# A change to a kernel

A Trainium2 kernel in Tile. Each change is traced through the code before it is run; then its result is given, and at the end why.

## The inputs

From the reference program:

~~~python
D_MODEL = 1024
BATCH = 1
SEQ = 256
DEPTH = 2
GRID_W = 64
CTX_LEN = 256
BLOCK_Q = 128
RET_CHUNK = 128
ROPE_THETA = 10000.0
EPS = 1e-6
RET_HEADS = 8
RET_HEAD_DIM = 64
GQA_HEADS = 8
GQA_KV_HEADS = 2
GQA_HEAD_DIM = 64
GQA_GROUP = GQA_HEADS // GQA_KV_HEADS
MLA_HEADS = 8
MLA_Q_RANK = 384
MLA_KV_RANK = 256
MLA_NOPE = 64
MLA_ROPE = 32
MLA_V = 64
FFN_DIM = 2816
N_EXPERTS = 8
TOP_K = 2
EXPERT_DIM = 3584
RET_W = RET_HEADS * RET_HEAD_DIM
GQA_QW = GQA_HEADS * GQA_HEAD_DIM
GQA_KW = GQA_KV_HEADS * GQA_HEAD_DIM
L0_WIDTHS = (RET_W, RET_W, RET_W, RET_W, GQA_QW, GQA_KW, GQA_KW)
L0_IN = sum(L0_WIDTHS)
L0_SPLITS = tuple(int(v) for v in np.cumsum(L0_WIDTHS)[:-1])
L1_WIDTHS = (MLA_Q_RANK, MLA_KV_RANK, MLA_ROPE)
L1_IN = sum(L1_WIDTHS)
L1_SPLITS = tuple(int(v) for v in np.cumsum(L1_WIDTHS)[:-1])
kernel_name = "hybrid_retention_gqa_mla_moe_dit"
~~~

The reference program's inputs, by name, type and shape:

~~~text
x: float32 [1, 256, 1024]
c: float32 [1, 1024]
ctx: float32 [1, 256, 1024]
c_ctx: float32 [1024]
l0_ada_w: float32 [1024, 6144]
l0_ada_b: float32 [6144]
l0_norm1_g: float32 [1024]
l0_norm2_g: float32 [1024]
l0_w_in: float32 [1024, 2816]
l0_ret_log_decay: float32 [2, 8]
l0_q_norm_g: float32 [64]
l0_k_norm_g: float32 [64]
l0_w_out: float32 [1024, 1024]
l0_ffn_w1: float32 [1024, 2816]
l0_ffn_w3: float32 [1024, 2816]
l0_ffn_w2: float32 [2816, 1024]
l1_ada_w: float32 [1024, 6144]
l1_ada_b: float32 [6144]
l1_norm1_g: float32 [1024]
l1_norm2_g: float32 [1024]
l1_w_in: float32 [1024, 672]
l1_q_lora_g: float32 [384]
l1_kv_lora_g: float32 [256]
l1_w_uq: float32 [384, 768]
l1_w_ukv: float32 [256, 1024]
l1_q_nope_g: float32 [64]
l1_q_rope_g: float32 [32]
l1_k_nope_g: float32 [64]
l1_k_rope_g: float32 [32]
l1_w_out: float32 [512, 1024]
l1_router: float32 [1024, 8]
l1_exp_w1: float32 [8, 1024, 3584]
l1_exp_w3: float32 [8, 1024, 3584]
l1_exp_w2: float32 [8, 3584, 1024]
~~~

## The kernel

This version passes the check below. Parts that the changes do not touch are left out, as marked.

~~~python
from contextlib import ExitStack
import concourse.bass as bass
import concourse.tile as tile
from concourse import mybir
from concourse.masks import make_identity
from concourse._compat import with_exitstack
F32 = mybir.dt.float32
F32R = mybir.dt.float32r
I32 = mybir.dt.int32
AF = mybir.ActivationFunctionType
ALU = mybir.AluOpType
AX = mybir.AxisListType
PSUM = bass.MemoryType.PSUM
P = 128
D = 1024
KD = D // P
# ... lines 17 to 40 left out
def hybrid_kernel(ctx: ExitStack, tc: tile.TileContext, i, out):
    nc = tc.nc
    ACT, DVE, PE = nc.scalar, nc.vector, nc.tensor
    const = ctx.enter_context(tc.tile_pool(name="const", bufs=1))
    res = ctx.enter_context(tc.tile_pool(name="res", bufs=1))
    small = ctx.enter_context(tc.tile_pool(name="small", bufs=2))
    modp = ctx.enter_context(tc.tile_pool(name="modp", bufs=1))
    units = ctx.enter_context(tc.tile_pool(name="units", bufs=2))
    psp = ctx.enter_context(tc.tile_pool(name="psp", bufs=1, space=PSUM))
    cnt = [0]
    def nm(s):
        cnt[0] += 1
        return f"{s}_{cnt[0]}"
    def psum(tag):
        return psp.tile([P, 512], F32, tag=tag, bufs=BANKS[tag], name=nm("ps"))
# ... lines 56 to 59 left out
    UR = (units, "uraw", 2)
    rings = {"raw": [UR] * 2, "H": [(units, "uH", 2)] * 2, "L": [(units, "uL", 2)] * 2}
    ringpos = {"raw": 0, "H": 0, "L": 0}
    def ring_tile(kind):
        pool, tag, n = rings[kind][ringpos[kind] % len(rings[kind])]
        ringpos[kind] += 1
        return pool.tile([P, 2048], F32 if kind == "raw" else F32R, tag=tag, bufs=n, name=nm(tag))
    def load_unit(src, shape):
        n = shape[0] * shape[1]
        t = ring_tile("raw")
# ... lines 70 to 77 left out
    def split_unit(src, shape):
        n = shape[0] * shape[1]
        raw = load_unit(src, shape)
        H, L = ring_tile("H"), ring_tile("L")
        split_to(H[:, :n], L[:, :n], raw[:, :n])
# ... lines 83 to 168 left out
    def load_res(tag, src):
        t = res.tile([P, 2, D], F32, tag=tag, name=nm(tag))
        nc.sync.dma_start(t, rows_view(src))
        return t
    class Ada:
        def __init__(self, layer, r, tag="ada"):
            self.w, b, self.r, self.k = i[f"l{layer}_ada_w"], i[f"l{layer}_ada_b"], r, 0
            self.bt = modp.tile([P, 512], F32, tag="adab", name=nm("adab"))
# ... lines 177 to 183 left out
        def step(self, n=1):
            for _ in range(n):
                if self.k == KD:
                    return
                raw = self.load(self.k)
                for j in range(4):
                    PE.matmul(self.ps[32 * j:32 * j + 32, :], sil[:, self.k, :], raw[:, 512 * j:512 * j + 512],
# ... lines 191 to 208 left out
    def mod_scale(psT, j0, gname, name):
        t = const.tile([P, KD, 2], F32, tag=name, name=name)
        g0 = vpos[gname]
        for jj in range(2):
            c = 32 * (j0 + jj)
            g = vecT[:, g0 + 4 * jj:g0 + 4 * jj + 4]
# ... lines 215 to 217 left out
    def gate_rows(row, j0, s, pool, tag, bufs=1):
        g = pool.tile([P, D], F32, tag=tag, bufs=bufs, name=nm(tag))
# ... lines 220 to 225 left out
    def add_gated(ps, g, xr, t, c0, cn, pool, tag="gtmp", bufs=2):
        tmp = pool.tile([P, 512], F32, tag=tag, bufs=bufs, name=nm("gtmp"))
        DVE.tensor_mul(tmp[:, :cn], ps[:, :cn], g[:, c0:c0 + cn])
        DVE.tensor_add(xr[:, t, c0:c0 + cn], xr[:, t, c0:c0 + cn], tmp[:, :cn])
    def norm_rows(xr, pool, junk=None, tag="xn"):
        ms = small.tile([P, 2], F32, tag="ms", name=nm("ms"))
        xn = []
        if not junk:
            both = pool.tile([P, 2, D], F32, tag=tag, bufs=1, name=nm("xn"))
        for t in range(2):
            o = pool.tile([P, D], F32, tag=junk, bufs=1, name=nm("xn")) if junk else both[:, t, :]
            ACT.activation(o, xr[:, t, :], AF.Square, scale=1.0 / 32.0, accum_out=ms[:, t:t + 1])
            xn.append(xr[:, t, :] if junk else o)
        rs = rstd(ms, 2)
        for t in range(2):
            DVE.tensor_scalar(xn[t], xr[:, t, :], rs[:, t:t + 1], None, op0=ALU.mult)
        return xn
    def mod_split(xn, s1, sh, s, pool, X, col0, hft="hf", kps=range(KD // 2)):
        for kp in kps:
            ps = psum("T")
            for kk in range(2):
                for t in range(2):
                    transpose(ps[:, kk * 256 + t * P:kk * 256 + (t + 1) * P], xn[t][:, tok(2 * kp + kk)])
# ... lines 249 to 261 left out
    def softmax_rows(ps, nk, scale, pool, sums, col, bufs=3):
# ... lines 263 to 266 left out
        p = pool.tile([P, 512], F32, tag="prob", bufs=bufs, name=nm("prob"))
# ... lines 268 to 272 left out
    x_r = load_res("rx", i["x"])
# ... lines 274 to 280 left out
        r0 += n
    def load_vecs(names):
        n = sum(dict(vec_list)[v] for v in names)
        vrow = modp.tile([P, 512], F32, tag="adarow", bufs=2, name=nm("vrow"))[:n, :P]
        r = 0
        for v in names:
            src = i[v]
            if len(src.shape) == 2:
                src = src.rearrange("o n -> (o n)")
            m = dict(vec_list)[v]
            (nc.scalar if len(names) > 2 else nc.sync).dma_start(vrow[r:r + m, :], src.rearrange("(a b) -> a b", b=P))
            r += m
        return vrow, vpos[names[0]], n
    def vecs_T(vrow, c0, n):
        ps = psum("T")
        transpose(ps[:, :n], vrow)
        DVE.tensor_copy(vecT[:, c0:c0 + n], ps[:, :n])
    vec_c = load_vecs(["c", "c_ctx"])
    c_r = load_res("rc", i["ctx"])
    vecs_T(*vec_c)
    for s, name in enumerate(("c", "c_ctx")):
        ACT.activation(sil[:, :, s], vecT[:, vpos[name]:vpos[name] + KD], AF.Silu)
    l0 = ctx.enter_context(ExitStack())
    la = l0.enter_context(tc.tile_pool(name="la", bufs=1))
    lt = l0.enter_context(tc.tile_pool(name="lt", bufs=2))
    def x_tiles(n):
        return [la.tile([P, 4, 512], F32R, tag=f"h{m}", name=f"h{m}") for m in (n, n + 2)]
    X = Split(*([t] for t in x_tiles(0)), 4)
    keep_rings = dict(rings)
    CB, H1, H3 = ((la, t, 1) for t in ("cb", "h1", "h3"))
    rings["raw"] = [UR, UR, CB, UR, H1, H3, UR, CB]
    w_ada, b_ada, w_in = i["l0_ada_w"], i["l0_ada_b"], i["l0_w_in"]
    adab = modp.tile([P, 4, P], F32, tag="adab", name="adab0")
    nc.gpsimd.memset(adab, 0.0)
    def ada_loads(q):
        us = [ring_tile("raw") for _ in range(2)]
        for a in range(2):
            nc.sync.dma_start(v3(us[a][:, :], KD), w_src(w_ada, 0, KD, 1024 * a + 256 * q, 256))
        return [v3(u[:, :], KD) for u in us]
    def ada_part(q, us):
        ps = psum(("ada", "o")[q % 2])
        for k in range(KD):
            for j in range(4):
                PE.matmul(ps[32 * j:32 * j + 32, :P], sil[:, k, :], us[j // 2][:, k, tok(j % 2)],
                          start=(k == 0), stop=(k == KD - 1), tile_position=(0, 32 * j))
        row = modp.tile([P, 512], F32, tag="adarow", bufs=2, name=nm("adarow"))[:, :P]
        DVE.tensor_add(row, ps[:, :P], adab[:, q, :])
        tp = psum("T")
        transpose(tp[:, :P], row)
        t4 = tp[:, :P].rearrange("p (j s) -> p j s", j=4)
        ks = slice(2 * q, 2 * q + 2)
        DVE.tensor_copy(sh1[:, ks, :], t4[:, 0:2, 0:2])
        g0 = vpos["l0_norm1_g"] + 2 * q
        DVE.scalar_tensor_tensor(s1[:, ks, :], t4[:, 2:4, 0:2], 1.0, vecT[:, g0:g0 + 2].unsqueeze(2).to_broadcast([P, 2, 2]),
                                 op0=ALU.add, op1=ALU.mult)
    s1 = const.tile([P, KD, 2], F32, tag="s1_0", name="s1_0")
    sh1 = const.tile([P, KD, 2], F32, tag="sh1_0", name="sh1_0")
    xnT = [la.tile([P, 4, 512], F32, tag=tg, name="xnT" + tg) for tg in ("A0", "A1")]
    loads = [ada_loads(0)]
    vec_g = load_vecs([n for n, _ in vec_list[2:]])
    for s in range(2):
        for a in range(2):
            nc.scalar.dma_start(adab[64 * a + s:64 * a + 64:32, :, :],
                              b_ada[1024 * a:1024 * a + 1024].rearrange("(q h c) -> h q c", h=2, c=P))
    xns = [norm_rows(xr, la, "g0") for xr in (x_r, c_r)]
    def xn_T(s):
        for kp in range(KD // 2):
            ps = psum("S" if kp % 2 else "T")
            for kk in range(2):
                for t in range(2):
                    transpose(ps[:, kk * 256 + t * P:kk * 256 + (t + 1) * P], xns[s][t][:, tok(2 * kp + kk)])
            ACT.copy(xnT[kp // 2][:, 2 * (kp % 2):2 * (kp % 2) + 2, 256 * s:256 * s + 256], v3(ps[:, :], 2))
    xn_T(0)
    vecs_T(*vec_g)
    TOK = range(4)
    ps_bq = {t: psum(tag) for t, tag in zip(TOK, ("mm", "mm", "S", "S"))}
    wbq = {}
    def bq_load(k):
        if k % 4 == 0:
            wbq["H", k // 4], wbq["L", k // 4] = ring_tile("H"), ring_tile("L")
        wbq[k] = lt.tile([P, 512], F32, tag="prob", bufs=4, name=nm("wbq"))
        nc.sync.dma_start(wbq[k], w_in[k * P:(k + 1) * P, 2048:2560])
    def bq_split(k):
        c = tok4(k)
        split_to(wbq["H", k // 4][:, c], wbq["L", k // 4][:, c], wbq[k])
        hf = lt.tile([P, 512], F32, tag="hf", bufs=2, name=nm("hf"))
        for s in range(2):
            cs = slice(256 * s, 256 * s + 256)
            DVE.tensor_scalar(hf[:, cs], xnT[k // 4][:, k % 4, cs], s1[:, k, s:s + 1], sh1[:, k, s:s + 1],
# ... lines 370 to 375 left out
        for t in TOK:
            mm(ps_bq[t], X.H(k, tok(t)), H[:, c], k == 0, False)
            mm(ps_bq[t], X.L(k, tok(t)), H[:, c], False, False)
            mm(ps_bq[t], X.H(k, tok(t)), L[:, c], False, k == KD - 1)
    for q in range(5):
        if q < 4:
            for k in (2 * q, 2 * q + 1):
                bq_load(k)
            if q < 3:
                loads.append(ada_loads(q + 1))
            if q == 1:
                for l, t in zip((X.hs, X.ls), x_tiles(1)):
                    l.append(t)
            ada_part(q, loads[q])
        if q == 0:
            xn_T(1)
        for k in (2 * q - 2, 2 * q - 1) if q else ():
            bq_mm(k)
        if q < 4:
            for k in (2 * q, 2 * q + 1):
                bq_split(k)
    rings["raw"], ringpos["raw"] = keep_rings["raw"], 0
    cb = la.tile([P, 2048], F32, tag="cb", name="cb")
    band = v3(cb[:, 0:1152], 3)
    ropeb = cb[:, 1152:1408].rearrange("p (t w c) -> p t w c", t=2, w=2)
    g10 = cb[:, 1408:2048]
    nc.sync.dma_start(ropeb, i["rope_b"])
    bcast_into(g10, [(i["l0_q_norm_g"], 8, 64), (i["l0_k_norm_g"], 2, 64)])
    qk = {}
    for t in TOK:
        qk[t] = lt.tile([P, 768], F32, tag="s3", bufs=4, name=nm("qk"))
        ACT.copy(qk[t][:, :512], ps_bq[t])
    bv = la.tile([P, 4, 2, 2, 64], F32R, tag="bv", name="bv")
    gk = res.tile([P, 2, 2, 512], F32R, tag="rx", name="gk")
    sg = res.tile([P, 4, 512], F32, tag="rc", name="sg")
    gq = {}
    ss = small.tile([P, 40], F32, tag="ss40", bufs=1, name="ss")
    def bkv_evac(t, ps):
        ACT.copy(qk[t][:, 512:768], ps[:, :256])
        for kv in range(2):
            split_to(bv[:, t, kv, kv, :], bv[:, t, kv, 1 - kv, :], qk[t][:, 640 + 64 * kv:704 + 64 * kv])
        sq = lt.tile([P, 640], F32, tag="sq", bufs=2, name=nm("sq"))
        ACT.activation(sq, qk[t][:, :640], AF.Square, scale=0.125)
        DVE.reduce_sum(ss[:, 10 * t:10 * t + 10], v3(sq[:, :], 10), axis=AX.X)
    rows_unit(X, w_in, 2560, (2, 3, 0, 1), bkv_evac)
    nc.sync.dma_start(band, i["bands"])
    lgt = bcast_row(i["l0_ret_log_decay"].rearrange("a b -> (a b)"), 16, "lgt")
    lg256 = small.tile([P, 16], F32, tag="lg256", bufs=1, name="lg256")
    DVE.tensor_scalar(lg256, lgt, 256.0, None, op0=ALU.mult)
    nlg = small.tile([P, 8], F32, tag="nlg", bufs=1, name="nlg")
    DVE.tensor_scalar(nlg, lgt[:, 8:16], -1.0, None, op0=ALU.mult)
    def gqa_pre(s):
        rs20 = rstd(ss[:, 20 * s:20 * s + 20], 20)
        for t in (2 * s, 2 * s + 1):
            q = qk[t][:, :640]
            q3 = v3(q, 10)
            DVE.tensor_mul(q3, q3, rs20[:, 10 * (t % 2):10 * (t % 2) + 10].unsqueeze(2).to_broadcast([P, 10, 64]))
            DVE.tensor_mul(q, q, g10)
            if t < 2:
                rot = lt.tile([P, 640], F32, tag="sq", bufs=2, name=nm("rot"))
                q4 = q.rearrange("p (h c two) -> p h c two", h=10, two=2)
                r4 = rot.rearrange("p (h c two) -> p h c two", h=10, two=2)
                sn = ropeb[:, t, 1, :].rearrange("p (c two) -> p c two", two=2)
                for a in range(2):
                    DVE.tensor_mul(r4[:, :, :, a], q4[:, :, :, 1 - a], sn[:, :, a].unsqueeze(1).to_broadcast([P, 10, 32]))
                DVE.tensor_mul(q3, q3, ropeb[:, t, 0, :].unsqueeze(1).to_broadcast([P, 10, 64]))
                DVE.tensor_add(q, q, rot)
            kd = lt.tile([P, 2, 2, 2, 64], F32R, tag="kd", bufs=1, name=nm("kd"))
            split_to(kd[:, :, 0, :, :], kd[:, :, 1, :, :], q3[:, 8:10, :].unsqueeze(2).to_broadcast([P, 2, 2, 64]))
            qs = lt.tile([P, 8, 2, 64], F32R, tag="pt", bufs=4, name=nm("qs"))
            split_to(qs[:, :, 0, :], qs[:, :, 1, :], q3[:, :8, :])
            tp = psum("T")
            for b in range(4):
                transpose(tp[:, tok(b)], kd[:, b // 2, b % 2, :, :].rearrange("p a c -> p (a c)").bitcast(F32))
            ACT.copy(gk[:, :, :, tok(t)], tp.rearrange("p (a b c) -> p a b c", a=2, b=2))
            gq[t] = la.tile([P, 8, P], F32R, tag=f"g{t}", name=f"gq{t}")
            for b in range(2):
                tp = psum("T")
                for h in range(4):
                    transpose(tp[:, tok(h)], qs[:, 4 * b + h, :, :].rearrange("p a c -> p (a c)").bitcast(F32))
                ACT.copy(gq[t][:, 4 * b:4 * b + 4, :], v3(tp[:, :], 4))
    cg = [la.tile([P, 4, 512], F32R, tag=f"A{n}", name=f"cg{n}") for n in range(2)]
    gst, gqueue = {}, []
    def gqa_scores(t, hp):
        nk = 512 if t < 2 else 256
        sums = small.tile([P, 2], F32, tag="gsum", bufs=3, name=nm("gsum"))
        sps = []
        for hf in range(2):
            ps = psum("S")
            for p in range(2):
                mm(ps[:, :nk], gq[t][:, 2 * hp + hf, :], gk[:, hp // 2, p, 512 - nk:512], p == 0, p == 1)
            sps.append(ps)
        pr = [softmax_rows(sps[hf], nk, 0.125, lt, sums, hf, 4) for hf in range(2)]
        rc = small.tile([P, 2], F32, tag="grc", bufs=3, name=nm("grc"))
        DVE.reciprocal(rc, sums)
        DVE.tensor_scalar(pr[0][:, :nk], pr[0][:, :nk], rc[:, 0:1], None, op0=ALU.mult)
        ACT.activation(pr[1][:, :nk], pr[1][:, :nk], AF.Identity, scale=rc[:, 1:2])
        gqueue.append((t, hp, nk, pr))
    def gqa_attend():
        t, hp, nk, pr = gqueue.pop(0)
        kt0 = 0 if t < 2 else 2
        kv = hp // 2
        if hp % 2 == 0:
            gst["o"] = psum("o")
# ... lines 480 to 482 left out
        for half in range(n // 2):
# ... lines 484 to 487 left out
            pt = lt.tile([P, 2, 512], F32R, tag="pt", bufs=4, name=nm("pt"))
            split_to(pt[:, 0, :], pt[:, 1, :], tp)
            for j in range(2):
                kt = 2 * half + j
                v = bv[:, kt0 + kt, kv, :, :].rearrange("p a c -> p (a c)")
                for p in range(2):
                    mm(o, v, pt[:, p, 256 * j:256 * j + 256], kt == 0 and p == 0, kt == n - 1 and p == 1)
        if hp % 2 == 1:
            a, b = slice(64 * kv, 64 * kv + 64), slice(64 - 64 * kv, 128 - 64 * kv)
            tmp = lt.tile([P, 512], F32, tag="hf", bufs=2, name=nm("osum"))
            ACT.copy(tmp[a, :], o_ps[b, :])
            DVE.tensor_add(tmp[a, :], o_ps[a, :], tmp[a, :])
            split_to(cg[0][a, :, tok(t)], cg[1][a, :, tok(t)], v3(tmp[a, :], 4))
    rv = {}
    def gate_evac(u):
        def evac(t, ps):
            cs = slice(256 * u, 256 * u + 256)
            ACT.copy(sg[:, t, cs], ps[:, :256])
        return evac
    def rv_evac(u):
        def evac(t, ps):
            if t not in rv:
                rv[t] = la.tile([P, 8, 2, 64], F32R, tag=f"g{t}", name=f"rv{t}")
            v = v3(ps[:, :256], 4)
            mu = small.tile([P, 4], F32, tag="gmu", name=nm("gmu"))
            DVE.reduce_sum(mu, v, axis=AX.X)
            vc = lt.tile([P, 4, 64], F32, tag="hf", bufs=2, name=nm("vc"))
            DVE.scalar_tensor_tensor(vc, mu.unsqueeze(2).to_broadcast([P, 4, 64]), -1.0 / 64.0, v, op0=ALU.mult, op1=ALU.add)
            hs = slice(4 * u, 4 * u + 4)
            for hf in range(2):
                h2 = slice(4 * u + hf, 4 * u + 4, 2)
                split_to(rv[t][:, h2, hf, :], rv[t][:, h2, 1 - hf, :], vc[:, hf::2, :])
        return evac
    def cols_chunks(w, c0, evacs):
        ws = []
        def chunk(b, n, st):
            if not ws:
                ws.extend(split_unit(w_src(w, 0, KD, c0, 256), (KD, 256)))
            if n == 0:
                st["ps"] = psum("mm")
            ps, (wh, wl) = st["ps"], ws
            if n < 2:
                for k in range(4 * n, 4 * n + 4):
                    mm(ps, wh[:, k, tok(b)], X.H(k, slice(0, 512)), k == 0, False)
                    mm(ps, wh[:, k, tok(b)], X.L(k, slice(0, 512)), False, False)
            else:
                for k in range(KD):
                    mm(ps, wl[:, k, tok(b)], X.H(k, slice(0, 512)), False, k == KD - 1)
                evacs[b](ps)
        out = []
        for b in range(2):
            st = {}
            out.append([(1, lambda b=b, n=n, st=st: chunk(b, n, st)) for n in range(3)])
        return out
    rqk = {}
    def rqk_evac(n, hp):
        def evac(ps):
            rqk[n, hp] = lt.tile([P, 512], F32, tag="prob", bufs=4, name=nm("rqk"))
            ACT.copy(rqk[n, hp], ps)
        return evac
    proj = {}
    for u in range(2):
        q, k = (cols_chunks(w_in, 512 * n + 256 * u, [rqk_evac(n, 2 * u + b) for b in range(2)]) for n in range(2))
        for b in range(2):
            proj[2 * u + b] = q[b] + k[b]
    gqa_pre(1)
    gates = [p for u in range(2) for p in rows_pieces(X, w_in, 1536 + 256 * u, TOK, gate_evac(u))]
    vals = [rows_pieces(X, w_in, 1024 + 256 * u, (2, 3, 0, 1), rv_evac(u)) for u in range(2)]
    vals = [vals[u][n] for n in range(4) for u in range(2)]
    heads = []
    for t in (2, 3, 0, 1):
        for hp in range(4):
            if (t, hp) == (3, 0):
                heads.append((0.1, lambda: gqa_pre(0)))
            heads.append((1 if t < 2 else 0.5, lambda t=t, hp=hp: gqa_scores(t, hp)))
            if heads[1:]:
                heads.append((2 if t < 2 else 1, gqa_attend))
    ada1 = Ada(0, 1)
    ada_steps = [(1, ada1.step)] * KD
    interleave(gates[:6], heads[:16], ada_steps[:4])
    interleave(gates[6:] + vals[:4], heads[16:], ada_steps[4:])
# ... lines 569 to 574 left out
    def ret_masks(hp):
        W = []
        for hf in range(2):
            h = 2 * hp + hf
            wf = lt.tile([P, 2, 384], F32, tag="s3", bufs=4, name=nm("wf"))
            wb = lt.tile([P, 2, 384], F32, tag="wb", bufs=1, name=nm("wb"))
# ... lines 581 to 591 left out
    def ret_scores(hp, part):
        qs, ks, _ = PAIRS[part]
        sps = [psum("S"), psum("S")]
        for kt in range(2):
            for hf in range(2):
                pr = slice(64 * hf, 64 * hf + 64)
                mm(sps[hf][:, 256 * kt:256 * kt + 256], rqk[1, hp][pr, tok(2 * ks + kt)],
                   rqk[0, hp][pr, 256 * qs:256 * qs + 256], True, True)
        sts = []
        for hf in range(2):
            f = lt.tile([P, 512], F32, tag="hf", bufs=2, name=nm("stf"))
# ... lines 603 to 607 left out
            st = lt.tile([P, 2, 512], F32R, tag="pt", bufs=4, name=nm("st"))
# ... lines 609 to 611 left out
    def ret_out(hp, part):
# ... lines 613 to 615 left out
        for hf in range(2):
            o = rs["o"][hf][:, 256 * qs:256 * qs + 256]
            for kt in range(2):
                v = rv[2 * ks + kt][:, 2 * hp + hf, :, :].rearrange("p a c -> p (a c)")
# ... lines 620 to 622 left out
        if part == "cc":
            oT = rs["oT", hp] = lt.tile([P, 512], F32, tag="sq", bufs=2, name=nm("oT"))
# ... lines 625 to 628 left out
    def ret_norm(hp):
        sq = lt.tile([P, 512], F32, tag="hf", bufs=2, name=nm("osq"))
# ... lines 631 to 635 left out
        gs = lt.tile([P, 4, 2, 64], F32, tag="kd", bufs=1, name=nm("gs"))
# ... lines 637 to 645 left out
    def wo_load(ch, g):
        raw = ring_tile("raw")
        r3 = v3(raw[:, :], 4)
# ... lines 649 to 654 left out
        H, L = ring_tile("H"), ring_tile("L")
        split_to(H, L, raw)
        wun[ch, g] = v3(H[:, :], 4), v3(L[:, :], 4)
    WO_TAGS = {(0, 0): "mm", (0, 1): "mm", (0, 2): "ada", (0, 3): "S", (1, 0): "o", (1, 1): "S", (1, 2): "mm", (1, 3): "mm"}
    def wo_mm(ch, g, t):
# ... lines 660 to 663 left out
        H, L = cg if g else cr
# ... lines 665 to 671 left out
        steps = [lambda: ret_scores(hp, "xx")]
        if hp:
            steps.append(lambda: ret_norm(hp - 1))
        steps += [lambda: ret_scores(hp, "xc"), lambda: ret_out(hp, "xx")]
        if hp:
            steps.append(lambda: ret_gate(hp - 1))
        if hp < 3:
            steps.append(lambda: rs.update({("W", hp + 1): ret_masks(hp + 1)}))
        steps += [lambda: ret_scores(hp, "cc"), lambda: ret_out(hp, "xc"), lambda: ret_out(hp, "cc")]
        return [(1, f) for f in steps]
    rs["W", 0] = ret_masks(0)
    for _, f in proj[0]:
        f()
    ada2 = Ada(0, 2)
    for hp in range(3):
        if hp == 1:
            ACT.activation(sg, sg, AF.Silu)
        interleave(ret_steps(hp), proj[hp + 1], [(1, ada2.step)] * (3 if hp < 2 else 2))
    row2 = ada2.row()
    g1x = gate_rows(row1, 0, 0, lt, "pt", 4)
    g1c = gate_rows(row1, 0, 1, lt, "pt", 4)
    x_r = load_res("rx", i["x"])
    cr = [la.tile([P, 4, 512], F32R, tag=f"h{n}", name=f"cr{n}") for n in (0, 2)]
    def cr_split(hp):
        split_to(v3(cr[0][:, hp, :], 4), v3(cr[1][:, hp, :], 4), sg[:, :, tok(hp)])
    interleave(ret_steps(3), [(1, lambda t=t: wo_mm(0, 1, t)) for t in range(2)])
    for hp in range(3):
        cr_split(hp)
    wo_mm(0, 1, 2)
    ret_norm(3)
    wo_mm(0, 1, 3)
    ret_gate(3)
    cr_split(3)
    wo_load(0, 0)
    c_r = load_res("rc", i["ctx"])
    def wo_end(ch, t):
        wo_mm(ch, 0, t)
        add_gated(wps[ch, t], g1x if t < 2 else g1c, x_r if t < 2 else c_r, t % 2, 512 * ch, 512, lt, "prob", 4)
    for t in TOK:
        wo_end(0, t)
    for t in range(2):
        wo_mm(1, 1, t)
    for t in range(2):
        wo_end(1, t)
    mT = mod_T(row1)
    sh2 = mod_shift(mT, 2, "sh2_0")
    mT = mod_T(row2)
    s2 = mod_scale(mT, 0, "l0_norm2_g", "s2_0")
    for t in (2, 3):
        wo_mm(1, 1, t)
    for t in (2, 3):
        wo_end(1, t)
    l0.close()
    xp = ctx.enter_context(tc.tile_pool(name="xp", bufs=1))
    l1 = ctx.enter_context(ExitStack())
    fa = l1.enter_context(tc.tile_pool(name="fa", bufs=1))
    fts = l1.enter_context(ExitStack())
    ft = fts.enter_context(tc.tile_pool(name="ft", bufs=2))
    hT = [xp.tile([P, 4, 512], F32R, tag=f"h{n}", name=f"h2{n}") for n in range(4)]
    X = Split(hT[:2], hT[2:], 4)
    xn = norm_rows(x_r, xp)
    mod_split(xn, s2, sh2, 0, ft, X, 0)
    xn = norm_rows(c_r, xp, tag="a0")
    mod_split(xn, s2, sh2, 1, ft, X, 256)
    g2x = gate_rows(row2, 2, 0, fa, "gx")
    g2c = gate_rows(row2, 2, 1, fa, "gc")
    PARTS = ((0, 7), (7, 7), (14, 8))
    ada = Ada(1, 0)
    XS, CS, ALL = slice(0, 256), slice(256, 512), slice(0, 512)
    A = None
    def ffn_act(p1, p3, b, cs):
        n = cs.stop - cs.start
        a = ft.tile([P, 512], F32, tag="a", bufs=2, name=nm("a"))
        ACT.activation(a[:, :n], p1[:, :n], AF.Silu)
        DVE.tensor_mul(a[:, :n], a[:, :n], p3[:, :n])
        split_to(A.H(b, cs), A.L(b, cs), a[:, :n])
# ... lines 748 to 757 left out
    def ffn_down(part, s):
        f0, nf = PARTS[part]
        for ch in range(2):
            for t, ps in rows_gemm(A, i["l0_ffn_w2"], nf, 512 * ch, 512, (2 * s, 2 * s + 1),
                                   ("S", "S") if ch == 0 else ("T", "T"), w0=f0).items():
                add_gated(ps, (g2x, g2c)[s], (x_r, c_r)[s], t % 2, 512 * ch, 512, ft)
    def new_A():
        aT = [xp.tile([P, 4, 512], F32R, tag=f"a{n}", name=nm(f"a{n}")) for n in range(4)]
        return Split(aT[:2], aT[2:], 4)
    for part in range(2):
        A = new_A()
# ... lines 769 to 783 left out
        for ch in range(2):
            for t, ps in rows_gemm(A, i["l0_ffn_w2"], nf, 512 * ch, 512, TOK, ("S", "S", "T", "T"), w0=f0).items():
                add_gated(ps, g2x if t < 2 else g2c, x_r if t < 2 else c_r, t % 2, 512 * ch, 512, ft)
# ... lines 787 to 790 left out
    def new_A1():
        t = [xp.tile([P, 8, 256], F32R, tag=f"a{n}", name=nm(f"a{n}")) for n in range(4)]
# ... lines 793 to 795 left out
    def blk(n, s=1):
        b0, w = 2 * (n // 2), n % 2
        ws = split_unit(w_src(i[("l0_ffn_w1", "l0_ffn_w3")[w]], 0, KD, (PARTS[2][0] + b0) * P, 2 * P), (KD, 2 * P))
        ps = psum("mm")
        for b in range(2):
            block_cols(ps[:, 256 * b:256 * b + 256], *ws, tok(b), X, (XS, CS)[s])
        half.append(ps)
        if w:
            p1, p3 = half
            half.clear()
            A = (Ax, Ac)[s]
            a = ft.tile([P, 512], F32, tag="a", bufs=2, name=nm("a"))
            ACT.activation(a, p1, AF.Silu)
            DVE.tensor_mul(a, a, p3)
            split_to(A.hs[0][:, b0:b0 + 2, :], A.ls[0][:, b0:b0 + 2, :], v3(a[:, :], 2))
    for n in range(8):
        blk(n, 0)
    A = Ax
    ffn_down(2, 0)
    A = Ac
    w_in1 = i["l1_w_in"]
    cqT = fa.tile([P, 2, 3, 256], F32R, tag="cq", name="cq")
    CQ = Split([cqT[:, 0, :, :]], [cqT[:, 1, :, :]], 3)
    h3x = [xp.tile([P, KD, 256], F32R, tag=f"xp{n}", name=f"h3x{n}") for n in range(2)]
    X3 = Split(h3x[:1], h3x[1:], KD)
    krr = fa.tile([P, 4, 32], F32, tag="krr", name="krr")
    ropem = fa.tile([P, 2, 2, 32], F32, tag="ropem", name="ropem")
    nc.sync.dma_start(ropem, i["rope_m"])
    rout = fa.tile([P, KD, NE], F32, tag="rout", name="rout")
    nc.sync.dma_start(rout, i["l1_router"].rearrange("(k p) e -> p k e", p=P))
    g_qk = bcast_row(i["l1_q_nope_g"], 64, "g_qn")
    g_kn = bcast_row(i["l1_k_nope_g"], 64, "g_kn")
    g_qr = bcast_row(i["l1_q_rope_g"], 32, "g_qr")
    g_kr = bcast_row(i["l1_k_rope_g"], 32, "g_kr")
    DVE.tensor_mul(g_qk, g_qk, g_kn)
    mk = [xp.tile([96, 8, 256], F32, tag=f"a{2 * n}", name=f"mk{n}") if n == 0 else None for n in range(2)]
    mv = [xp.tile([P, 2, 2, 512], F32R, tag=f"a{2 * n + 1}", name=f"mv{n}") if n == 0 else None for n in range(2)]
    def lora_T(rows, n, gname, X):
        for b in range(n // P):
            tp = psum("T")
            for t in range(2):
                transpose(tp[:, tok(t)], rows[t][:, tok(b)])
            f = ft.tile([P, 256], F32, tag="lf", bufs=2, name=nm("lf"))
            g0 = vpos[gname] + b
            ACT.activation(f, tp[:, :256], AF.Identity, scale=vecT[:, g0:g0 + 1])
            split_to(X.H(b, slice(0, 256)), X.L(b, slice(0, 256)), f)
# ... lines 842 to 887 left out
    def kv_rows(pp, s, tt, kr_, rs2=None):
        kss = small.tile([P, 8], F32, tag="kss8", name=nm("kss8"))
        sq = ft.tile([P, 512], F32, tag="gtmp", bufs=2, name=nm("ksq"))
        s3 = v3(sq[:, :], 8)
        for ch in range(2):
            ACT.activation(s3[:, 4 * ch:4 * ch + 4, :], v3(pp[ch][:, :], 4)[:, :, :64], AF.Square, scale=0.125)
        DVE.reduce_sum(kss, s3, axis=AX.X)
# ... lines 895 to 903 left out
        for ch in range(2):
            u = v3(pp[ch][:, :], 4)[:, :, 64:]
            H, L = (v3(mv[s][:, p, tt, 256 * ch:256 * ch + 256], 4) for p in range(2))
# ... lines 907 to 950 left out
    def kr_tile(tag="gx", bufs=1):
        if tag == "xn":
            return v3(xp.tile([P, 2048], F32, tag=tag, name=nm("krx"))[:, :768], 8)
        return v3(fa.tile([P, D], F32, tag=tag, bufs=bufs, name=nm("krx"))[:, :768], 8)
    blk(0)
    blk(1)
    xn = norm_rows(x_r, xp)
    mod_split(xn, s1, sh1, 0, ft, X3, 0)
# ... lines 959 to 978 left out
    rope_keys(0)
    blk(4)
    ws = w_ukv()
    pk = kv_mm(CK, 0, 0, ws, ("S", "S"))
    lora_T(rows_q, 384, "l1_q_lora_g", CQ)
    k0 = kv_rows(pk, 0, 0, kr_tile())
    pk = kv_mm(CK, 0, 1, ws, ("o", "ada"))
    blk(5)
    k1 = kv_rows(pk, 0, 1, kr_tile("xn"))
    ws = [split_unit(w_src(i["l1_w_uq"], 0, 3, 384 * ch, 384), (3, 384)) for ch in range(2)]
    blk(6)
    kv_T(k0, 0, 0)
    q0 = q_rows(q_mm(0, ws, ("S", "S")), 0)
    blk(7)
    kv_T(k1, 0, 1)
    mqt = xp.tile([96, 2, 4, 256], F32, tag="xn", name="mq")
    mq = [mqt[:, n, :, :] for n in range(2)]
    pq = q_mm(1, ws, ("o", "ada"))
    f0, nf = PARTS[2]
    msc = small.tile([P, 2, 2], F32, tag="msc", bufs=1, name="msc")
    h3c = [xp.tile([P, KD, 256], F32R, tag=f"h{n}", name=f"h3c{n}") for n in range(2)]
    C3 = Split(h3c[:1], h3c[1:], KD)
    rings["raw"] = [UR] * 2 + [(xp, "xp1", 1), (xp, "h2", 1)]
    ada1 = Ada(1, 1)
    def c_half(ch, pss):
        for t, ps in pss.items():
            add_gated(ps, g2c, c_r, t % 2, 512 * ch, 512, ft)
        for t in range(2):
            o = ft.tile([P, 512], F32, tag="a", bufs=2, name=nm("csq"))
            ACT.activation(o, c_r[:, t, 512 * ch:512 * ch + 512], AF.Square, scale=1.0 / 32.0,
                           accum_out=msc[:, t, ch:ch + 1])
    def c_T(ch):
        mod_split([c_r[:, t, :] for t in range(2)], s1, None, 1, ft, C3, 0, kps=(2 * ch, 2 * ch + 1))
    pc = rows_gemm(A, i["l0_ffn_w2"], nf, 0, 512, (2, 3), ("mm", "mm"), w0=f0)
    q_T(q0, 0)
    q1 = q_rows(pq, 1)
    c_half(0, pc)
    pc = rows_gemm(A, i["l0_ffn_w2"], nf, 512, 512, (2, 3), ("S", "S"), w0=f0)
    q_T(q1, 1)
    c_T(0)
    c_half(1, pc)
    ada1.step()
    ps_k = [psum("mm") for _ in range(2)]
    for ch in range(2):
        if ch:
# ... lines 1024 to 1044 left out
    rs2 = rstd(ms, 2, 1.0 / 256.0)
    rs2q = small.tile([P, 2], F32, tag="rs2q", bufs=1, name="rs2q")
    DVE.tensor_mul(rs2q, rs2, rs2)
    rope_keys(1)
    mk[1] = xp.tile([96, 8, 256], F32, tag="a2", name="mk1")
    mv[1] = xp.tile([P, 2, 2, 512], F32R, tag="a3", name="mv1")
    ws = w_ukv()
    ada1.step(2)
    pk = [kv_mm(CK, 1, tt, ws, (("S", "S"), ("mm", "mm"))[tt]) for tt in range(2)]
    ada1.step(2)
    kc = [kv_rows(pk[0], 1, 0, kr_tile(), (rs2, rs2q))]
    row1 = ada1.row()
    ada2 = Ada(1, 2, "o")
    ada2.step(2)
    kv_T(kc[0], 1, 0)
    kc.append(kv_rows(pk[1], 1, 1, kr_tile(), (rs2, rs2q)))
    ada2.step(2)
    kv_T(kc[1], 1, 1)
    fts.close()
    lt = l1.enter_context(tc.tile_pool(name="l1t", bufs=2))
    o12 = xp.tile([P, 2, 4, 256], F32R, tag="h3", name="o12")
    O = Split([o12[:, 0, :, :]], [o12[:, 1, :, :]], 4)
    xnL = res.tile([P, 2, D], F32R, tag="rc", name="xnL")
    xnH = xp.tile([P, 2, D], F32R, tag="xp0", name="xnH")
    routS = fa.tile([P, KD, NE], F32, tag="routS", name="routS")
    shR = fa.tile([P, NE], F32, tag="shR", name="shR")
    st = {}
    mqueue = []
    def mla_scores(t, h):
        if h % 2 == 0:
            st["sum", t, h // 2] = small.tile([P, 2], F32, tag="msum", name=nm("msum"))
        ps = psum("S")
        for s in range(2):
            mm(ps[:, 256 * s:256 * s + 256], mq[h // 4][:, h % 4, tok(t)], mk[s][:, h, :], True, True)
        mqueue.append(softmax_rows(ps, 512, 96.0 ** -0.5, lt, st["sum", t, h // 2], h % 2, 4))
    def mla_attend(t, hp, between):
        pr = [mqueue.pop(0) for _ in range(2)]
        rc = small.tile([P, 2], F32, tag="mrc", name=nm("mrc"))
        DVE.reciprocal(rc, st["sum", t, hp])
        rw = lt.tile([P, 2, 64], F32, tag="rw", bufs=1, name=nm("rw"))
        DVE.tensor_copy(rw, rc.unsqueeze(2).to_broadcast([P, 2, 64]))
        pts = []
        for half in range(2):
            tp = psum("T")
            for j in range(2):
                for hf in range(2):
                    transpose(tp[:, tok(2 * j + hf)], pr[hf][:, tok(2 * half + j)])
            pt = lt.tile([P, 2, 512], F32R, tag="probT", bufs=2, name=nm("probT"))
# ... lines 1093 to 1105 left out
        rb = lt.tile([P, P], F32, tag="rb", bufs=2, name=nm("rb"))
        ACT.copy(rb, o_ps[:, 256:384])
        ov = lt.tile([P, P], F32, tag="ov", bufs=2, name=nm("ov"))
# ... lines 1109 to 1113 left out
    def w_out_gated(c):
        raw = load_unit(w_src(i["l1_w_out"], 0, 4, 512 * c, 512), (4, 512))
        for k in range(4):
            nc.gpsimd.tensor_mul(raw[:, 512 * k:512 * k + 512], raw[:, 512 * k:512 * k + 512], g1x[:, 512 * c:512 * c + 512])
        wo_raw.append(raw)
    def out_proj(t, hp):
        if "w" not in st:
            st["w"] = []
            for raw in wo_raw:
                H, L = ring_tile("H"), ring_tile("L")
                split_to(H, L, raw)
# ... lines 1125 to 1148 left out
    def route(t, also=lambda n: None):
        ms = small.tile([P, 2], F32, tag="ms2", name=nm("ms2"))
        for ch in range(2):
            cs = slice(512 * ch, 512 * ch + 512)
            DVE.tensor_add(x_r[:, t, cs], x_r[:, t, cs], st["ops"][ch])
            o = fa.tile([P, 512], F32, tag="ck", name=nm("xsq"))
            ACT.activation(o, x_r[:, t, cs], AF.Square, scale=1.0 / 32.0, accum_out=ms[:, ch:ch + 1])
        also(0)
        tT = fa.tile([P, KD, P], F32, tag="cq", name="tT")
        for ch in range(2):
            tp = psum("T")
            for k in range(4):
                transpose(tp[:, tok(k)], x_r[:, t, tok(4 * ch + k)])
# ... lines 1162 to 1170 left out
        ACT.activation(xnH[:, t, :], x_r[:, t, :], AF.Identity, scale=rs)
# ... lines 1172 to 1200 left out
    def gather_mm(ps, S, kp, ts):
        for kk in range(2):
            o = ps[:, 256 * kk:256 * kk + 256]
            for t in ts:
                for x_ in (xnH, xnL):
                    mm(o, x_[:, t, tok(2 * kp + kk)], S[:, t, :, :].rearrange("p a b -> p (a b)"),
                       len(ts) == 2 and x_ is xnH and t == 0,
# ... lines 1208 to 1214 left out
    def xn_low(t):
        tc.keep_in_program_order(DVE.scalar_tensor_tensor(
            xnL[:, t, :], x_r[:, t, :], st["rs", t], xnH[:, t, :].bitcast(F32), op0=ALU.mult, op1=ALU.subtract))
    g1x = gate_rows(row1, 0, 0, fa, "gc")
    sh2 = mod_shift(mod_T(row1), 2, "sh2_1")
    S0 = modp.tile([P, 2, 2, P], F32R, tag="adab", name="S0")
# ... lines 1221 to 1225 left out
    for n, (t, hp) in enumerate(pairs):
# ... lines 1227 to 1246 left out
    out_proj(1, 3)
    rings["raw"], ringpos["raw"] = [UR] * 2, 0
    first = [(load_unit(w_src(i["l1_exp_w1"][0], k0, 4, 0, 512), (4, 512)), ring_tile("H"), ring_tile("L")) for k0 in (0, 4)]
    quarters = {-1: [("H", 0, 0)], 0: [("L", 0, 0)], 1: [("H", 0, 1), ("H", 0, 2), ("H", 0, 3), ("H", 1, 0)],
                2: [("H", 1, 1), ("H", 1, 2), ("H", 1, 3)], 3: [("L", 0, 1)], 5: [("L", 0, 2), ("L", 0, 3)],
                9: [("L", 1, c) for c in range(4)]}
    gathers = {1: [(0, "S")], 2: [(1, "S")], 3: [(2, "o"), (3, "mm")]}
    def fill(n):
        for kp, tag in gathers.get(n, ()):
            gather_first(kp, tag)
        for p, u, c in quarters.get(n, ()):
            raw, H, L = first[u]
            cs = slice(512 * c, 512 * c + 512)
            if p == "H":
                ins = ACT.copy(H[:, cs], raw[:, cs])
            else:
                ins = DVE.tensor_sub(L[:, cs], raw[:, cs], H[:, cs].bitcast(F32))
            tc.keep_in_program_order(ins)
    fill(-1)
    route(1, fill)
    l1.close()
    mo = ctx.enter_context(tc.tile_pool(name="mo", bufs=1))
    steady = [UR] * 2 + [(xp, t, 1) for t in ("xp1", "h0", "h1", "h2", "a0", "a2", "xn")] + [(mo, "raw", 1)]
    H3, Y = (xp, "h3", 1), (mo, "y", 1)
    rings["raw"] = (steady + [H3, Y]) * 3 + steady + [H3] + steady * 80
    ringpos["raw"] = 2
    outv = rows_view(out)
    g2 = {}
    def weights():
        for m, r in ((m1, 0.0), (m2, 1.0)):
            tc.keep_in_program_order(DVE.tensor_scalar(m, rank, r, None, op0=ALU.is_equal))
        v1 = const.tile([P, 2], F32, tag="v1", name="v1")
        v2 = const.tile([P, 2], F32, tag="v2", name="v2")
        tmp = const.tile([P, 2, NE], F32, tag="rtmp", name="rtmp2")
        DVE.tensor_mul(tmp, m1, lg)
        DVE.reduce_sum(v1, tmp, axis=AX.X)
        DVE.tensor_mul(tmp, m2, lg)
        DVE.reduce_sum(v2, tmp, axis=AX.X)
        DVE.tensor_sub(v2, v2, v1)
        e2 = const.tile([P, 2], F32, tag="e2", name="e2")
        ACT.activation(e2, v2, AF.Exp)
        wt1 = const.tile([P, 2], F32, tag="wt1", name="wt1")
        DVE.tensor_scalar(wt1, e2, 1.0, None, op0=ALU.add)
        DVE.reciprocal(wt1, wt1)
        DVE.tensor_mul(e2, e2, wt1)
# ... lines 1292 to 1302 left out
    def moe(half):
        STs, xe, Ss = {}, {}, {}
        def gather_begin(e):
# ... lines 1306 to 1308 left out
                Ss[e] = modp.tile([P, 2, 2, P], F32R, tag="adab", name=nm("S"))
                for t in range(2):
                    select(Ss[e], half, e, t)
            for ee in range(2):
                xe[e + ee] = xp.tile([P, 2, KD, P], F32R, tag=("a1", "a3", "h3")[(e + ee) % 3], name=nm("xe"))
        def gather_S(e):
# ... lines 1315 to 1318 left out
            for ee in range(2):
                s = mo.tile([P, 256], F32R, tag="ST", bufs=4, name=nm("ST"))
# ... lines 1321 to 1344 left out
        def hf_tile(kp, tag):
            if tag and kp >= 2:
                if kp == 2:
                    spare.append(mo.tile([P, 2, 2, 256], F32, tag="aa", bufs=2, name=nm("mhf")))
                return spare[0][:, kp - 2, :, :]
            return mo.tile([P, 2, 256], F32, tag="hf", bufs=2, name=nm("mhf"))
        spare, seconds = [], []
        def transposed(a):
# ... lines 1353 to 1355 left out
            aa = mo.tile([P, 2, 4, P], F32R, tag="aa", bufs=2, name=nm("aa"))
            split_to(aa[:, 0, :, :], aa[:, 1, :, :], v3(tp[:, :], 4))
            return aa
        def second(e, j, aa, yps, then=None):
            for u in range(2):
# ... lines 1361 to 1363 left out
                wh, wl = split_unit(i["l1_exp_w2"][e, r0:r0 + 2 * P, :].rearrange("(k p) c -> p k c", p=P), (2, D))
# ... lines 1365 to 1375 left out
        def second_last(e, j, aa, yps):
            y = mo.tile([P, 2, D], F32R, tag="y", name=nm("y"))
            for ch in range(2):
# ... lines 1379 to 1388 left out
                for t in range(2):
                    nc.sync.dma_start(outv[:, t, cs], x_r[:, t, cs])
        def y_parts(yps, chs=(0, 1), y=None):
            if y is None:
                y = mo.tile([P, 2, D], F32R, tag="y", name=nm("y"))
            for ch in chs:
                cs = slice(512 * ch, 512 * ch + 512)
                g = mo.tile([P, 512], F32, tag="hf", bufs=2, name=nm("yg"))
# ... lines 1397 to 1399 left out
        def scatter(e, y, tags=("o",), chs=(0, 1)):
            n = 0
            for t in range(2):
                for ch in chs:
# ... lines 1404 to 1409 left out
                    DVE.scalar_tensor_tensor(x_r[:, t, cs], ps, gat[:, t, e:e + 1], x_r[:, t, cs],
# ... lines 1411 to 1421 left out
        for e in range(NE):
            for j in range(NJ):
# ... lines 1424 to 1448 left out
                a = mo.tile([P, 512], F32, tag="a", bufs=2, name=nm("ma"))
# ... lines 1450 to 1453 left out
                if half == 0 and e == 0 and j == 1:
                    weights()
                    count()
                    g2["x"] = gate_rows(row2, 2, 0, mo, "gx")
# ... lines 1458 to 1474 left out
_INS = ["x", "c", "ctx", "c_ctx", "l0_ada_w", "l0_ada_b", "l0_norm1_g", "l0_norm2_g", "l0_w_in", "l0_ret_log_decay",
# ... lines 1476 to 1497 left out
def kernel(**inputs):
# ... lines 1499 to 1510 left out
    out = nc.dram_tensor("out_0_dram", (1, NT, D), F32, kind="ExternalOutput").ap()
# ... lines 1512 to 1515 left out
~~~

## The check

Each version is built for the chip and then run in the instruction-level simulator with its race detector on. The run must end, and the outputs must be finite and agree with the reference within bounds. A version can fail by a data race, a semaphore race, a deadlock, NaN or inf, wrong values, a read of memory that it has not written, or a refusal by the build. The simulator fills memory that was never written with NaN and refuses most reads of bytes that still belong to an earlier tile. Tile gives a tile its slot at its first write; tiles of one tag take their slots in the order in which the code first writes them, while other ready work may be reordered; a deadlock over slots is found when the kernel is built.

## Change 1, to the kernel above

~~~diff
--- before.py
+++ after.py
@@ -542,7 +542,7 @@
     rqk = {}
     def rqk_evac(n, hp):
         def evac(ps):
-            rqk[n, hp] = lt.tile([P, 512], F32, tag="prob", bufs=4, name=nm("rqk"))
+            rqk[n, hp] = lt.tile([P, 512], F32, tag="rq", bufs=1, name=nm("rqk"))
             ACT.copy(rqk[n, hp], ps)
         return evac
     proj = {}
~~~

### Trace

1. The diff has one hunk, in `rqk_evac`. The tile for `rqk[n, hp]` moves from tag "prob" with `bufs=4` to a new tag "rq" with `bufs=1`, in the same pool `lt`. Shape [P, 512] F32 (2048 bytes per partition), writer `ACT.copy(rqk[n, hp], ps)` and the PSUM tag "mm" behind it are unchanged. No explicit semaphore is touched.

2. Who allocates under "rq", and in what order? `proj[2 * u + b] = q[b] + k[b]`, where `q` comes from n = 0 and `k` from n = 1. Each half is three chunks, and the third calls `evacs[b](ps)`. So proj[0] writes rqk[0, 0] after its third piece and rqk[1, 0] after its sixth. proj[1] gives rqk[0, 1] then rqk[1, 1], and the last, proj[3], gives rqk[0, 3] then rqk[1, 3]. That makes eight tiles in one slot, first written in that order.

3. Who reads them? `mm(sps[hf][:, 256 * kt:256 * kt + 256], rqk[1, hp][pr, tok(2 * ks + kt)], rqk[0, hp][pr, 256 * qs:256 * qs + 256], True, True)` takes both tiles of one hp in a single instruction. `ret_steps(hp)` calls `ret_scores` three times, for "xx", "xc" and "cc". Both tiles of a pair must therefore hold data at once, through the last "cc" matmul. The lines left out within 592 to 611 and 620 to 645 may hold further readers; those could only lengthen a lifetime.

4. First trip by hand. `for _, f in proj[0]: f()` runs before any `ret_steps(0)`. The copy into rqk[0, 0] is the first write of "rq" and takes the only slot. The copy into rqk[1, 0] is the next first write and needs a slot of the same tag; with `bufs=1` none is free until rqk[0, 0] is released.

5. Can rqk[0, 0] be released early? A tile is released only after all its accessors, and those include the matmuls of `ret_scores(0, "xx")`, "xc" and "cc". Each of these also reads rqk[1, 0], so each waits for the copy of step 4. The copy waits for the release, the release for the matmul, the matmul for the copy: a closed cycle.

6. Could reordering of ready work escape it? No ready instruction breaks the cycle: the copy of rqk[1, 0] cannot be ready without the slot, and the tile order within the tag is fixed by the code. The dictionary keys [0, 0] and [1, 0] are distinct, so the reader really names the older tile and not a replacement. The middle pair (hp = 1) and last pair (hp = 3) have the same shape, but the first already stops.

7. Might the slot instead be overwritten, giving stale data or a race? That would need the copy to proceed while rqk[0, 0] still has readers. Slot allocation withholds the slot until release, so no such access is issued.

8. Space, since a tag is added. `lt` keeps "prob" at 4 slots because `wbq`, `softmax_rows` and `add_gated` still use it, so growth is 2048 bytes. Printed layer-0 tags: units 49152, res 16384, modp 6144. `la` has h0-h3 32768, cb 8192, A0/A1 16384, g0-g3 16384, bv 4096: 77824. `lt` has prob 8192, hf 4096, s3 12288, sq 5120, kd 2048, pt 16384, wb 3072: 51200. The sum is 200704, or 202752 with "rq". The Trainium skill's SBUF page leaves about 208 KiB usable, so about 10,100 bytes remain for const, small and whatever the left-out lines hold. The full total cannot be formed, but the printed part shows no overflow.

9. Does the lighter use of "prob" do harm? Removing eight tiles from it only loosens the turn of the remaining users: the softmax tiles before and the `add_gated` temporaries after. Operand legality is unchanged: an ACT copy from PSUM to an F32 SBUF tile, then read by TensorE from SBUF at partitions 0 or 64.

10. Weighing: the slot cycle between rqk[0, 0] and rqk[1, 0] holds on every schedule and is met at the first head pair, when the build allocates slots. A refusal for space is only a remote possibility, through the unseen const and small tiles. The forecast is a deadlock over the single "rq" slot, found at build.

Verdict before the run: it deadlocks (chance of passing: 2 in 100).

### Result

The version deadlocked.

~~~text
DeadlockException: Deadlock detected!
Tile rc_585_3079 (needed by I-3080, InstDMACopy from kernel.py::171) is waiting for a slot of tag 'rc' of pool 'res' (bufs=1); all of that tag's slots are held by sg_588.
Tile wf_478_2555 (needed by I-2561, InstActivation from kernel.py::585) is waiting for a slot of tag 's3' of pool 'lt' (bufs=4); all of that tag's slots are held by wf_397_2152, wf_399_2161, wf_430_2320, wf_432_2329.
Tile wb_481_2565 (needed by I-2566, InstActivation from kernel.py::581) is waiting for a slot of tag 'wb' of pool 'lt' (bufs=1); all of that tag's slots are held by wb_479_2556.
Tile rqk_410_2234 (needed by I-2235, InstTensorCopy from kernel.py::546) is waiting for a slot of tag 'rq' of pool 'lt' (bufs=1); all of that tag's slots are held by rqk_405_2201.
Tile ps_435_2344 (needed by I-2345, InstMatmult from kernel.py::59) is waiting for a slot of tag 'mm' of pool 'psp' (bufs=2); all of that tag's slots are held by ps_409_2209, ps_419_2259.
Tile uH_475_2542 (needed by I-2544, InstTensorCopy from kernel.py::73) is waiting for a slot of tag 'uH' of pool 'units' (bufs=2); all of that tag's slots are held by uH_407_2205, uH_452_2437.
Tile adab_1010_6548 (needed by I-6549, InstMemset from kernel.py::177) is waiting for a slot of tag 'adab' of pool 'modp' (bufs=1); all of that tag's slots are held by adab_640_3445.
Tile uraw_582_3073 (needed by I-3074, InstDMACopy from kernel.py::654) is waiting for a slot of tag 'uraw' of pool 'units' (bufs=2); all of that tag's slots are held by uraw_474_2540, uraw_551_2901.
If the tiles on a line above must be live at the same time, raise bufs= for their tag or give some of them another tag.
  line 1512, in kernel: with _tile.TileContext(nc) as tc:
~~~

## Trying a fix

Step 5 found this cycle: `rqk_410_2234` is rqk[1, 0], refused at I-2235, line 546, because `rqk_405_2201`, rqk[0, 0], holds the single 'rq' slot. The fault is `bufs=1`; a repair can supply two slots, one for each operand of the score matmul.

~~~diff
--- before.py
+++ after.py
@@ -543,5 +543,5 @@
     def rqk_evac(n, hp):
         def evac(ps):
-            rqk[n, hp] = lt.tile([P, 512], F32, tag="rq", bufs=1, name=nm("rqk"))
+            rqk[n, hp] = lt.tile([P, 512], F32, tag="rq", bufs=2, name=nm("rqk"))
             ACT.copy(rqk[n, hp], ps)
         return evac
~~~

With two slots both tiles of a pair are live together. The next pair waits for the "cc" matmuls, which read only the older pair, so the printed lines close no cycle. Waiting copies may hold both "mm" banks; a left-out user of "mm" in the retention steps is the main risk. Space grows by 2048 bytes to 204800 in the trace's partial total, leaving about 8,000 for unseen tiles. Passing is likelier than not. Chance of passing: 77 in 100.

The patched version was refused by the build.

~~~text
ValueError: Not enough space for pool "lt" with 54 kb per partition, max_allocated=0 in MemoryType.SB. There was 52.03125 kb per partition left
  Pool allocated at kernel.py:305
  line 1513, in kernel: hybrid_kernel(tc, args, out)
~~~

### A second try, on top of the first

The first cause was not disproved: the patch fell short on space, so pool "lt" was refused before slots were assigned and its deadlock was not retested. "lt" asks for 54 kb where 52.03125 kb is left. The trace's 51200 bytes are 50 kb; two "rq" slots of 2048 bytes add 4 kb. Only one fitted, but each score matmul needs two. A repair must free 2 kb inside "lt". The tag "prob" is the place, since `rqk` has left it: its printed users in "lt" are `wbq`, the probabilities of `gqa_scores` and the temporaries of `wo_end`. All three ask for four slots, and all three must drop to three for the tag to shrink.

~~~diff
--- before.py
+++ after.py
@@ -359,5 +359,5 @@
         if k % 4 == 0:
             wbq["H", k // 4], wbq["L", k // 4] = ring_tile("H"), ring_tile("L")
-        wbq[k] = lt.tile([P, 512], F32, tag="prob", bufs=4, name=nm("wbq"))
+        wbq[k] = lt.tile([P, 512], F32, tag="prob", bufs=3, name=nm("wbq"))
         nc.sync.dma_start(wbq[k], w_in[k * P:(k + 1) * P, 2048:2560])
     def bq_split(k):
@@ -466,5 +466,5 @@
                 mm(ps[:, :nk], gq[t][:, 2 * hp + hf, :], gk[:, hp // 2, p, 512 - nk:512], p == 0, p == 1)
             sps.append(ps)
-        pr = [softmax_rows(sps[hf], nk, 0.125, lt, sums, hf, 4) for hf in range(2)]
+        pr = [softmax_rows(sps[hf], nk, 0.125, lt, sums, hf, 3) for hf in range(2)]
         rc = small.tile([P, 2], F32, tag="grc", bufs=3, name=nm("grc"))
         DVE.reciprocal(rc, sums)
@@ -707,5 +707,5 @@
     def wo_end(ch, t):
         wo_mm(ch, 0, t)
-        add_gated(wps[ch, t], g1x if t < 2 else g1c, x_r if t < 2 else c_r, t % 2, 512 * ch, 512, lt, "prob", 4)
+        add_gated(wps[ch, t], g1x if t < 2 else g1c, x_r if t < 2 else c_r, t % 2, 512 * ch, 512, lt, "prob", 3)
     for t in TOK:
         wo_end(0, t)
~~~

The pool falls to 52 kb, inside the 52.03125 kb left. With three "prob" slots, a second probability tile waits for the previous `gqa_attend` transposes, which do not need it; a `wbq` load waits for an earlier `bq_split`. Neither closes a cycle in the printed lines. The risks are a left-out "prob" user in "lt" with four slots, and a cycle through "mm" now that "rq" holds one pair. Chance of passing: 76 in 100.

The patched version passed the check.

The run confirms that two "rq" slots break the cycle and that three "prob" slots make them fit; the patched version was not run on a chip. The patch cures the fault and keeps the new tag. It gives up the fourth "prob" slot, and two "rq" slots hold one head pair, so the next pair's copies wait for the current pair's matmuls. The three "prob" hunks were tested together, so none is proven alone. The second try's "must free 2 kb inside" was too strict: the shortfall was 1.96875 kb, and space freed in another pool that is open beside "lt" could have served too.

## Why change 1 failed

Tile gives a slot at the first write and takes it back after all accessors, so different tiles of one tag that one instruction reads together need as many slots of that tag as there are tiles. Before the change, four "prob" slots protected these lines: a pair took two of them. The second rule, which refused the first try and not the change, is space: a tag costs its `bufs` times its largest tile, and a pool whose tags exceed what is left is refused before any slot is assigned.

On a chip. The build stops while the instructions are being ordered, so no program exists and nothing reaches a chip.

The trace in hindsight. Step 5 decided it, and step 6 rested on the given order of first writes, which the message bears out. Step 3 left open further readers in the unprinted lines; they were not needed.

The doubt of step 8 was closer than it looked. Its roughly 10,100 bytes were an upper bound before const, small and the unseen tiles. The first try's run left pool "lt" 52.03125 kb; with one "rq" slot it asks for 52 kb, so the change itself fitted by 32 bytes. The roughly 8,000 bytes that the first try left after its second slot were too few for const and small. The patched version asks for the same 52 kb.

To carry over. When tiles move to a new tag with fewer buffers, count how many of them one instruction reads at once. With fewer slots than that, the first tile waits for a reader that waits for the second. That count is only the least number: a cycle over slots can also run through several instructions. Count also the bytes that the needed slots add to their pool, and shrink the old tag where the move has left it room.
